# A change to a kernel

A Trainium2 kernel in Tile for eight cores. Each change is traced through the code before it is run; then its result is given, and at the end why.

## The inputs

From the reference program:

~~~python
D_MODEL = 1024
BATCH = 1
SEQ = 1024
DEPTH = 1
CHUNK = 64
QBLK = 128
N_MEM = 256
HEAD_DIM = 64
FOX_HEADS = 8
FOX_W = FOX_HEADS * HEAD_DIM
SWA_HEADS = 8
SWA_KV_HEADS = 2
SWA_Q_W = SWA_HEADS * HEAD_DIM
SWA_KV_W = SWA_KV_HEADS * HEAD_DIM
WINDOW = 128
WINDOW_CHUNKS = WINDOW // CHUNK
MEM_HEADS = 4
MEM_HEAD_DIM = 128
MEM_W = MEM_HEADS * MEM_HEAD_DIM
N_BRANCH = 3
ROPE_THETA = 10000.0
D_FF = ((8 * D_MODEL + 3 * 256 - 1) // (3 * 256)) * 256
EPS = 1e-6
IN_SPLITS = (FOX_W, FOX_W, FOX_W, FOX_HEADS, SWA_Q_W, SWA_KV_W, SWA_KV_W, MEM_W, N_BRANCH * D_MODEL)
D_IN = sum(IN_SPLITS)
kernel_name = 'hybrid_fox_swa_memxattn_gated_block'
_drawn_inputs = setup_float32
def setup_float32(seed: int = 0) -> dict:
    key = jax.random.key(0)
    ks = jax.random.split(key, 20)
    f32 = jnp.float32
    def nrm(k, shape, fan_in):
        return jax.random.normal(k, shape, f32) * (fan_in ** -0.5)
    def gain(k, dim):
        return 1.0 + 0.05 * jax.random.normal(k, (DEPTH, dim), f32)
    return {
        'x': jax.random.normal(ks[0], (BATCH, SEQ, D_MODEL), f32),
        'mem': jax.random.normal(ks[1], (BATCH, N_MEM, D_MODEL), f32),
        'g_mix_pre': gain(ks[2], D_MODEL),
        'g_mix_post': gain(ks[3], D_MODEL),
        'w_in': nrm(ks[4], (DEPTH, D_MODEL, D_IN), D_MODEL),
        'b_fgate': 3.0 + 0.5 * jax.random.normal(ks[5], (DEPTH, FOX_HEADS), f32),
        'b_branch': 0.02 * jax.random.normal(ks[6], (DEPTH, N_BRANCH * D_MODEL), f32),
        'sinks': 0.5 * jax.random.normal(ks[7], (DEPTH, SWA_HEADS), f32),
        'g_mem': gain(ks[8], D_MODEL),
        'w_mem_kv': nrm(ks[9], (DEPTH, D_MODEL, 2 * MEM_W), D_MODEL),
        'w_o_fox': nrm(ks[10], (DEPTH, FOX_W, D_MODEL), FOX_W),
        'w_o_swa': nrm(ks[11], (DEPTH, SWA_Q_W, D_MODEL), SWA_Q_W),
        'w_o_mem': nrm(ks[12], (DEPTH, MEM_W, D_MODEL), MEM_W),
        'w_out': nrm(ks[13], (DEPTH, D_MODEL, D_MODEL), D_MODEL),
        'g_ffn_pre': gain(ks[14], D_MODEL),
        'g_ffn_post': gain(ks[15], D_MODEL),
        'w_ffn_in': nrm(ks[16], (DEPTH, D_MODEL, 2 * D_FF), D_MODEL),
        'w_ffn_out': nrm(ks[17], (DEPTH, D_FF, D_MODEL), D_FF),
    }
def setup_float32(seed=0):
    import zlib
    import numpy as np
    out = dict(_drawn_inputs(seed))
    spreads = {}
    factors = {'b_branch': 8.0, 'sinks': 64.0, 'g_mem': 2.951}
    for name, (base, spread) in spreads.items():
        noise = np.random.default_rng([zlib.crc32(name.encode()), seed]).standard_normal(out[name].shape)
        drawn = base * np.exp(spread * noise) if base else spread * noise
        out[name] = __import__('jax').numpy.asarray(drawn.astype(out[name].dtype))
    for name, factor in factors.items():
        out[name] = (out[name] * factor).astype(out[name].dtype)
    return out
def setup_inputs():
    return {k: jnp.asarray(v).astype(jnp.bfloat16) for k, v in setup_float32(0).items()}
~~~

## The kernel

This version passes the check below. Lines that stand in the diff are not repeated here, as marked.

~~~python
import numpy as np
import ml_dtypes
import concourse.bass as bass
from concourse import mybir
from concourse.kernels.custom_comms.operand import get_peer_info
from concourse.libnrt import PhysicalAddress, logical_to_physical_core_id
bf = mybir.dt.bfloat16
f32 = mybir.dt.float32
A = mybir.ActivationFunctionType
OP = mybir.AluOpType
X = mybir.AxisListType.X
DATA = mybir.DependencyInfo(mybir.DependencyClass.Sync, mybir.DependencyReason.DATA)
G8 = [list(range(8))]
D, S, M, FF = 1024, 1024, 256, 2816
NEG = -1e30
O_FQ, O_FK, O_FV, O_FL, O_SQ, O_SK, O_SV, O_MQ, O_GL = 0, 512, 1024, 1536, 1544, 2056, 2184, 2312, 2824
def input_shard_spec():
    return {"x": (None, ("core_a", "core_b", "hbm"), None)}
def _consts():
    b = np.zeros((128, 512), np.float32)
    b[:, 0:128] = np.eye(128)
    q = np.arange(128)
    b[:, 128:256] = np.where(q[None, :] <= q[:, None], 0.0, NEG)
    b[:, 256:384] = np.where(q[:, None] <= q[None, :], 0.0, NEG)
    for o in (0, 64):
        for i in range(32):
            b[o + 32 + i, 384 + o + i] = -1.0
            b[o + i, 384 + o + 32 + i] = 1.0
    inv = np.float32(10000.0) ** (-np.arange(32, dtype=np.float32) / np.float32(32))
    ang = np.arange(S, dtype=np.float32)[None, :] * inv[:, None].astype(np.float32)
    cs = np.concatenate([np.tile(np.cos(ang), (4, 1)), np.tile(np.sin(ang), (4, 1))], axis=1)
    t = np.zeros((128, 256), np.float32)
    t[:, 0:128] = (q[:, None] <= q[None, :]).astype(np.float32)
    t[:, 128:256] = 1.0
    return b.astype(ml_dtypes.bfloat16), cs.astype(ml_dtypes.bfloat16), t
def kernel(tc, ins, outs):
    nc = tc.nc
    PE, V, ACT, POOL, SP = nc.tensor, nc.vector, nc.scalar, nc.gpsimd, nc.sync
    out = outs[0][0]
    w_in = ins["w_in"][0].rearrange("(k p) c -> p k c", p=128)
    w_mkv = ins["w_mem_kv"][0].rearrange("(k p) c -> p k c", p=128)
    w_out_d = ins["w_out"][0].rearrange("(k p) c -> p k c", p=128)
    w_fi_d = ins["w_ffn_in"][0].rearrange("(k p) c -> p k c", p=128)
    w_fo_d = ins["w_ffn_out"][0].rearrange("(j p) c -> p j c", p=128)
    x_d, mem_d = ins["x"][0], ins["mem"][0]
    cb_np, cs_np, tri_np = _consts()
    cb_d, cs_d, tri_d = nc.inline_tensor(cb_np, "cb"), nc.inline_tensor(cs_np, "cs"), nc.inline_tensor(tri_np, "tri")
    pid = nc.partition_id()
    P = tc.sbuf_pool(name="persist", bufs=1)
    pp = P.__enter__()
    PS = tc.psum_pool(name="psum", bufs=1)
    ps = PS.__enter__()
# ... lines 53 to 65 stand in the diff
    wp = W.__enter__()
    def wt(name, shape, dt=bf):
        return wp.tile(list(shape), dt, name=name, tag=name)
    recv_a = wt("recv_a", [128, 8, 128])
    recv_m = wt("recv_m", [128, 8, 128])
# ... lines 71 to 85 stand in the diff
        return ep.tile(list(shape), dt, name=name, tag=name)
    mb_ = [et(f"memx{b}", [128, D]) for b in range(2)]
    xs_ = [et(f"xs{b}", [128, D]) for b in range(3)]
    junk = [et(f"junk{b}", [128, D]) for b in range(2)]
    wB, wA, cs = et("wB", [128, 8, 128]), et("wA", [128, 8, 128]), et("cs", [128, 2048])
    rA, rB = et("rA", [128, S]), et("rB", [128, S])
    wV, tri = et("wV", [128, 8, 130]), et("tri", [128, 256], f32)
    fq, fk, vf = et("fq", [128, S]), et("fk", [128, S]), et("vf", [128, 8, 65])
    pfs = [et(f"pf{i}", [128, S]) for i in range(3)]
    pTs = [et(f"pT{i}", [128, 8, 128]) for i in range(3)]
    oof, send_f = et("oof", [128, 8, 64]), et("send_f", [64, 8, 128])
    sq, sk, skx = et("sq", [128, S]), et("sk", [128, S]), et("skx", [128, S])
    vs, vsx = et("vs", [128, 8, 65]), et("vsx", [128, 8, 65])
    pw, pwT, oos = et("pw", [128, 8, 128]), et("pwT", [128, 8, 128]), et("oos", [128, 8, 128])
    send_s = et("send_s", [128, 8, 128])
    wMK, wMV, wMQ = et("wMK", [128, 8, 128]), et("wMV", [128, 8, 128]), et("wMQ", [128, 8, 128])
    memT, kmT, vm = et("memT", [128, 8, M]), et("kmT", [128, M]), et("vm", [128, 2, 129])
    mqT, pmq, pm = et("mqT", [128, 512]), et("pmq", [128, 4, M]), et("pm", [128, 2, 4, 128])
    om, send_m = et("om", [128, 4, 128]), et("send_m", [128, 8, 128])
    hs = et("hs", [128, 4, 2, 128])
    hT = [et(f"hT{c}", [128, 8, 2, 128]) for c in range(4)]
    wG, bg, bg32 = et("wG", [128, 8, 384]), et("bg", [128, 3]), et("bg32", [128, 3], f32)
    gz = [et(f"gz{i}", [128, S]) for i in range(3)]
    CC = tc.collective(replica_groups=G8, shared_outs=[t[:] for t in hT] + [recv_a[:], recv_m[:], recv_g[:]], sems=10)
    cc = CC.__enter__()
    *s_h, s_fox, s_swa, s_mem, s_g0, s_g1, s_g2 = cc.sems
    s_gate = (s_g0, s_g1, s_g2)
    kvh, mh, qhalf = pid // 4, pid // 2, pid % 2
    def load_g(i, n):
        SP.dma_start(out=gvec[:, i, :], in_=ins[n][0].rearrange("(k p) -> p k", p=128))
        V.tensor_copy(gv32[:, i, :], gvec[:, i, :])
    SP.dma_start(out=x_own[:], in_=x_d)
    ACT.dma_start(out=cb[:], in_=cb_d[:, :])
    load_g(0, "g_mix_pre")
    for o, c in ((0, O_FQ), (64, O_FK)):
        SP.dma_start(out=wB[:, :, o:o + 64], in_=w_in[:, :, bass.ds(pid * 64 + c, 64)])
    SP.dma_start(out=wA[:, :, 0:64], in_=w_in[:, :, bass.ds(pid * 64 + O_SQ, 64)])
    SP.dma_start(out=wA[:, :, 64:128], in_=w_in[:, :, bass.ds(kvh * 64 + O_SK, 64)])
    POOL.memset(fq[64:67, :], 1.0)
    for t in (vf, vs, vsx):
# ... lines 126 to 135 stand in the diff
    V.tensor_tensor(ms[:], ms2_[:, 0:1], ms2_[:, 1:2], op=OP.add)
    rstd(ms[:], r[:], 1, "x")
    for c in range(2):
        V.tensor_scalar(xs_[0][:, 512 * c:512 * c + 512], x_own[:, 512 * c:512 * c + 512], r[:], None, op0=OP.mult)
    i_h = []
    for c in range(4):
        if c % 2 == 0:
            tp = bank("po"[c // 2], "tp", (128, 4, 128), bf)
        for kk in range(2):
            k = 2 * c + kk
            PE.transpose(tp[:, k % 4, :], xs_[0][:, k * 128:(k + 1) * 128], ident)
        for kk in range(2):
            k = 2 * c + kk
            if k % 2 == 0:
                V.tensor_scalar(hs[:, c, kk, :], tp[:, k % 4, :], gv32[:, 0, k:k + 1], None, op0=OP.mult)
            else:
                ACT.activation(hs[:, c, kk, :], tp[:, k % 4, :], A.Copy, scale=gv32[:, 0, k:k + 1])
        i_h.append(cc.remote_dma_broadcast_einops(hT[c][:], hs[:, c], remote_sem=s_h[c], repeat="R p k f -> S p R k f"))
    for c in range(4):
        cc.wait_inc(s_h[c], i_h[c], acquire=[hT[c][:]])
    def hcols(k, h):
        return hT[k // 2][:, 4 * h:4 * h + 4, k % 2, :]
    first = SP.dma_start(out=wV[:, :, 0:64], in_=w_in[:, :, bass.ds(pid * 64 + O_FV, 64)])
    tc.add_manual_dep(first.ins, cc.last_trigger.ins.name, DATA, reason="sends first")
    with tc.issue_after(first.ins):
        SP.dma_start(out=wV[:, :, 64:128], in_=w_in[:, :, bass.ds(kvh * 64 + O_SV, 64)])
        SP.dma_start(out=wV[:, :, 128:129], in_=w_in[:, :, bass.ds(pid + O_FL, 1)])
        SP.dma_start(out=small[:, 0:1], in_=ins["b_fgate"][0, bass.ds(pid, 1)].partition_broadcast(128))
        SP.dma_start(out=small[:, 1:2], in_=ins["sinks"][0, bass.ds(pid, 1)].partition_broadcast(128))
        for b in range(2):
            SP.dma_start(out=mb_[b][:], in_=mem_d[b * 128:(b + 1) * 128, :])
        load_g(1, "g_mem")
        SP.dma_start(out=cs[:], in_=cs_d[:, :])
        SP.dma_start(out=tri[:], in_=tri_d[:, :])
        SP.dma_start(out=wMK[:], in_=w_mkv[:, :, bass.ds(mh * 128, 128)])
        SP.dma_start(out=wMV[:], in_=w_mkv[:, :, bass.ds(mh * 128 + 512, 128)])
        SP.dma_start(out=wG[:], in_=w_in[:, :, bass.ds(pid * 384 + O_GL, 384)])
        SP.dma_start(out=bg[:], in_=ins["b_branch"][0, bass.ds(pid * 384, 384)].rearrange("(i p) -> p i", p=128))
        SP.dma_start(out=wMQ[:], in_=w_in[:, :, bass.ds(mh * 128 + O_MQ, 128)])
        w_fs, w_m, w_o = wt("w_fs", [128, 8, D]), wt("w_m", [128, 4, D]), wt("w_o", [128, 8, D])
        for h in range(2):
            sl = slice(h * 512, h * 512 + 512)
            SP.dma_start(out=w_fs[0:64, :, sl], in_=ins["w_o_fox"][0].rearrange("(r p) c -> p r c", p=64)[:, :, sl])
# ... lines 179 to 210 stand in the diff
            w, h = (wB, wB, wA, wA)[j], j % 2
            for k in range(2 * c, 2 * c + 2):
                PE.matmul(pqk[j][:], w[:, k, :], hcols(k, h), start=k == 0, stop=k == 7)
    for h in range(2):
        sl = slice(h * 512, h * 512 + 512)
        ACT.activation(fq[0:64, sl], pqk[h][0:64, :], A.Copy, scale=0.125)
        V.tensor_copy(fk[0:64, sl], pqk[h][64:128, :])
    fl = et("fl", [128, 8], f32)
    for g in ((0, 1, 2), (3, 4, 5), (6, 7)):
        n, t0 = len(g), g[0]
        pv = bank("psb"[t0 // 3], "pv", (128, 3, 129))
        for i, t in enumerate(g):
            for k in range(8):
                PE.matmul(pv[:, i, :], hT[k // 2][:, t, k % 2, :], wV[:, k, 0:129], start=k == 0, stop=k == 7)
        V.tensor_scalar(fl[:, t0:t0 + n], pv[:, 0:n, 128], sm32[:, 0:1], None, op0=OP.add)
        V.tensor_copy(vf[:, t0:t0 + n, 0:64], pv[:, 0:n, 0:64])
        ACT.copy(vs[:, t0:t0 + n, 0:64], pv[:, 0:n, 64:128])
    na, ee, ll, lf = (et(n, [128, 8], f32) for n in ("na", "ee", "ll", "lf"))
    V.scalar_tensor_tensor(na[:], fl[:], -1.0, fl[:], op0=OP.mult, op1=OP.min)
    ACT.activation(ee[:], na[:], A.Exp)
    ACT.activation(ll[:], ee[:], A.Ln, bias=1.0)
    V.scalar_tensor_tensor(lf[:], fl[:], 0.0, ll[:], op0=OP.min, op1=OP.subtract)
    pc = bank("p", "pc", (128, 8))
    PE.matmul(pc[:], tri[:, 0:128], lf[:], start=True, stop=False)
    for j in range(1, 8):
        PE.matmul(pc[:, j:8], tri[:, 128:256], lf[:, 0:8 - j], start=False, stop=j == 7)
    ncum, r1, r2 = (et(n, [128, 8], f32) for n in ("ncum", "r1", "r2"))
    ext = et("ext", [128, 8, 3])
    V.tensor_scalar(ncum[:], pc[:], -1.0, None, op0=OP.mult)
    V.tensor_copy(ext[:, :, 0], ncum[:])
    V.tensor_tensor(r1[:], ncum[:], ext[:, :, 0], op=OP.subtract)
    V.tensor_copy(ext[:, :, 1], r1[:])
    V.tensor_tensor(r2[:], r1[:], ext[:, :, 1], op=OP.subtract)
    V.tensor_copy(ext[:, :, 2], r2[:])
    px = bank("p", "px", (128, 8, 128), bf)
# ... lines 246 to 251 stand in the diff
        V.tensor_tensor(rB[:, sl], pqk[2 + h][:], cs[:, 1024 + h * 512:1536 + h * 512], op=OP.mult)
        for o, dst in ((0, sq), (64, sk)):
            pr = bank("bm"[o // 64], "pr")
            PE.matmul(pr[0:64, :], ident[:, o:o + 64], rA[:, sl], start=True, stop=False)
            PE.matmul(pr[0:64, :], perm[:, o:o + 64], rB[:, sl], start=False, stop=True)
            if o == 0:
                ACT.activation(dst[0:64, sl], pr[0:64, :], A.Copy, scale=0.125)
            else:
                ACT.copy(dst[0:64, sl], pr[0:64, :])
    sk4 = sk[0:64, :].rearrange("p (n c) -> p n c", c=128)
    skx4 = skx[0:64, :].rearrange("p (n c) -> p n c", c=128)
    POOL.tensor_copy(skx4[:, :, 0:64], sk4[:, :, 0:64])
    POOL.tensor_copy(skx4[:, 1:8, 64:128], sk4[:, 0:7, 64:128])
    POOL.tensor_copy(skx4[:, 0:1, 64:128], sk4[:, 0:1, 0:64])
    POOL.tensor_copy(vsx[0:64, :, 0:64], vs[0:64, :, 0:64])
    POOL.tensor_copy(vsx[64:128, 1:8, 0:64], vs[64:128, 0:7, 0:64])
    pk = bank("m", "pk", (128, M))
    for k in range(8):
        PE.matmul(pk[:], wMK[:, k, :], memT[:, k, :], start=k == 0, stop=k == 7)
    V.tensor_copy(kmT[:], pk[:])
    pvm = bank("m", "pvm", (128, 2, 128))
    for b in range(2):
        for k in range(8):
            PE.matmul(pvm[:, b, :], memT[:, k, b * 128:(b + 1) * 128], wMV[:, k, :], start=k == 0, stop=k == 7)
    V.tensor_copy(vm[:, :, 0:128], pvm[:])
    pq = bank("m", "pq")
# ... lines 278 to 283 stand in the diff
    es = et("es", [128, 8], f32)
    for h in range(2):
        ss = bank("b", "ss", (128, 4, 128))
        hs_ = slice(4 * h, 4 * h + 4)
        for i in range(4):
            n = 4 * h + i
            PE.matmul(ss[0:64, i, :], sq[0:64, n * 128:n * 128 + 64], skx[0:64, n * 128:(n + 1) * 128], start=True, stop=True)
            PE.matmul(ss[64:128, i, :], sq[0:64, n * 128 + 64:(n + 1) * 128], sk[0:64, n * 128:(n + 1) * 128], start=True, stop=True)
        V.tensor_reduce(nms0[:, hs_], ss[:], axis=X, op=OP.max, negate=True)
        V.tensor_scalar(nms[:, hs_], nms0[:, hs_], nsink[:], None, op0=OP.min)
        for i in range(4):
            n = 4 * h + i
            ACT.activation(pw[:, n, :], ss[:, i, :], A.Exp, bias=nms[:, n:n + 1])
        ACT.activation(es[:, hs_], nms[:, hs_], A.Exp, bias=sm32[:, 1:2])
        ptw = bank("b", "ptw", (128, 4, 128), bf)
        for i in range(4):
            PE.transpose(ptw[:, i, :], pw[:, 4 * h + i, :], ident)
        V.tensor_copy(pwT[:, hs_, :], ptw[:])
        po = bank("b", "pos", (128, 4, 65))
        for i in range(4):
            n = 4 * h + i
            if n == 0:
                PE.matmul(po[0:64, i, :], pwT[0:64, 0, 0:64], vsx[0:64, 0, :], start=True, stop=True)
            else:
                PE.matmul(po[0:64, i, :], pwT[:, n, 0:64], vsx[:, n, :], start=True, stop=True)
            PE.matmul(po[64:128, i, :], pwT[:, n, 64:128], vs[:, n, :], start=True, stop=True)
        dn, rd = et(f"dns{h}", [128, 4, 1], f32), et(f"rds{h}", [128, 4, 1], f32)
        V.tensor_tensor(dn[:], po[:, :, 64:65], es[:, hs_].unsqueeze(2), op=OP.add)
        V.reciprocal(rd[:], dn[:])
        V.tensor_tensor(oos[:, hs_, 64:128], po[:, :, 0:64], rd[:].to_broadcast([128, 4, 64]), op=OP.mult)
        pt2 = bank("b", "pt2s", (128, 4, 128), bf)
        for b in range(4):
            PE.transpose(pt2[64:128, b, :], oos[:, 4 * h + b, 64:128], ident)
        V.tensor_copy(send_s[64:128, hs_, :], pt2[64:128, :, :])
    i_swa = cc.remote_dma_broadcast_einops(recv_a[64:128], send_s[64:128], remote_sem=s_swa, rearrange="R p S f -> S p R f")
    nmm = et("nmm", [128, 4], f32)
    for g in range(2):
        sm = bank("m", "sm", (128, 2, M))
        for i in range(2):
            b = 2 * g + i
            PE.matmul(sm[:, i, :], mqT[:, b * 128:(b + 1) * 128], kmT[:], start=True, stop=True)
# ... lines 325 to 331 stand in the diff
                PE.transpose(ptm[:, j, i, :], pmq[:, 2 * g + i, j * 128:(j + 1) * 128], ident)
        V.tensor_copy(pm[:, :, 2 * g:2 * g + 2, :], ptm[:])
        po = bank("m", "pom", (128, 2, 129))
        for i in range(2):
            for j in range(2):
                PE.matmul(po[:, i, :], pm[:, j, 2 * g + i, :], vm[:, j, :], start=j == 0, stop=j == 1)
        rd = et(f"rdm{g}", [128, 2, 1], f32)
        V.reciprocal(rd[:], po[:, :, 128:129])
        V.tensor_tensor(om[:, 2 * g:2 * g + 2, :], po[:, :, 0:128], rd[:].to_broadcast([128, 2, 128]), op=OP.mult)
    pt_ = bank("m", "pt_", (128, 4, 128), bf)
    for b in range(4):
        PE.transpose(pt_[:, b, :], om[:, b, :], ident)
    V.tensor_copy(send_m[:, bass.ds(qhalf * 4, 4), :], pt_[:])
    i_mem = cc.remote_dma_broadcast_einops(recv_m[:], send_m[:], remote_sem=s_mem, rearrange="R p S f -> S p R f")
    i_gate = []
    with tc.high_priority(offset=-1200):
        for i in range(3):
            for h in range(2):
                sl = slice(h * 512, h * 512 + 512)
# ... lines 351 to 357 stand in the diff
    for h in (1, 0):
        for b in (3, 2, 1, 0):
            i = 4 * h + b
            w = (i + 1) * 128
            pf, pT = pfs[nb % 3], pTs[nb % 3]
            nb += 1
            scs = []
            for c in range(0, w, 512):
                c1 = min(w, c + 512)
                last = c1 == w
                sc = bank("s", "sc")
                PE.matmul(sc[:, 0:c1 - c], fq[0:67, i * 128:(i + 1) * 128], fk[0:67, c:c1], start=True, stop=not last)
                if last:
                    PE.matmul(sc[:, i * 128 - c:w - c], ident, maskq, start=False, stop=True)
                V.tensor_reduce(nmf[:, i:i + 1] if last else nmf0[:, i:i + 1], sc[:, 0:c1 - c], axis=X, op=OP.max, negate=True)
                scs.append((sc, c, c1))
# ... lines 374 to 380 stand in the diff
            if i % 2:
                V.tensor_copy(pT[:, 0:i + 1, :], pp_[:, 0:i + 1, :])
            else:
                ACT.copy(pT[:, 0:i + 1, :], pp_[:, 0:i + 1, :])
            po = bank("o", "pof", (128, 65))
            for j in range(i + 1):
                PE.matmul(po[:], pT[:, j, :], vf[:, j, :], start=j == 0, stop=j == i)
            rd = et(f"rdf{i}", [128, 1], f32)
            V.reciprocal(rd[:], po[:, 64:65])
            V.tensor_scalar(oof[:, i, :], po[:, 0:64], rd[:], None, op0=OP.mult)
        pt2 = bank("o", "pt2", (128, 4, 128), bf)
        for b in range(4):
            PE.transpose(pt2[0:64, b, :], oof[:, 4 * h + b, :], ident)
        V.tensor_copy(send_f[:, 4 * h:4 * h + 4, :], pt2[0:64, :, :])
    i_fox = cc.remote_dma_broadcast_einops(recv_a[0:64], send_f[:], remote_sem=s_fox, rearrange="R p S f -> S p R f")
    EP.__exit__(None, None, None)
    FP = tc.sbuf_pool(name="late", bufs=1, reuse_waits="tile")
    fp = FP.__enter__()
    def lt(name, shape, dt=bf):
        return fp.tile(list(shape), dt, name=name, tag=name)
    recent = []
    def paced(out, in_):
        d = SP.dma_start(out=out, in_=in_)
        if len(recent) >= 3:
            tc.add_manual_dep(d.ins, recent[-3].ins.name, DATA, reason="pacing")
        recent.append(d)
    wfi = []
    for g in range(11):
        t = lt(f"wfi{g}", [128, 8, 2, 256])
        for kh in range(2):
            for ac in range(2):
# ... lines 412 to 477 stand in the diff
    rp = RP.__enter__()
    def rt(name, shape, dt=bf):
# ... lines 480 to 541 stand in the diff
    PS.__exit__(None, None, None)
    P.__exit__(None, None, None)
~~~

## The check

Each version is built for the chip and then run in the instruction-level simulator with its race detector on. The run must end, and the outputs must be finite and agree with the reference within bounds. A version can fail by a data race, a semaphore race, a deadlock, NaN or inf, wrong values, a read of memory that it has not written, or a refusal by the build. The simulator fills memory that was never written with NaN and refuses most reads of bytes that still belong to an earlier tile. Tile gives a tile its slot at its first write; tiles of one tag take their slots in the order in which the code first writes them, while other ready work may be reordered; a deadlock over slots is found when the kernel is built.

## Change 1, to the kernel above

~~~diff
--- before.py
+++ after.py
@@ -53,13 +53,6 @@
     BUFS = {"s": 3, "p": 1, "o": 1, "b": 1, "m": 1, "g": 1}
     def bank(tag, name, shape=(128, 512), dt=f32):
         return ps.tile(list(shape), dt, name=name, tag=tag, bufs=BUFS[tag])
-    class after:
-        def __init__(self, ins):
-            self.c = tc.issue_after(getattr(ins, "ins", ins))
-        def __enter__(self):
-            return self.c.__enter__()
-        def __exit__(self, *a):
-            return self.c.__exit__(*a)
     def pt(name, shape, dt=bf):
         return pp.tile(list(shape), dt, name=name, tag=name)
     W = tc.sbuf_pool(name="wo", bufs=1, side="right")
@@ -71,15 +64,15 @@
     recv_g = wt("recv_g", [128, 8, 3, 128])
     cb = pt("cb", [128, 512])
     ident, maskq, perm = cb[:, 0:128], cb[:, 128:256], cb[:, 384:512]
-    eps, lnhalf = pt("eps", [128, 1], f32), pt("lnhalf", [128, 1], f32)
+    eps, ones = pt("eps", [128, 1], f32), pt("ones", [128, 128])
     V.memset(eps[:], 1e-6)
-    V.memset(lnhalf[:], float(np.log(0.5)))
+    V.memset(ones[:], 1.0 / 1024)
     ACT.preload_act_table_set("natural_log_exp_and_others")
-    gvec = pt("gvec", [128, 3, 8])
-    gv32 = pt("gv32", [128, 3, 8], f32)
+    gvec = pt("gvec", [128, 5, 8])
+    gv32 = pt("gv32", [128, 5, 8], f32)
     small, sm32 = pt("small", [128, 2]), pt("sm32", [128, 2], f32)
     x_own = pt("x_own", [128, D])
-    gp = pt("gp", [128, 2, D])
+    xT = pt("xT", [128, 8, 128])
     EP = tc.sbuf_pool(name="early", bufs=1)
     ep = EP.__enter__()
     def et(name, shape, dt=bf):
@@ -126,10 +119,10 @@
         POOL.memset(t[:, :, 64:65], 1.0)
     POOL.memset(vm[:, :, 128:129], 1.0)
     POOL.memset(send_m[:], 0.0)
-    def rstd(src, dst, n, name, bias=0.0):
+    def rstd(src, dst, n, name):
         l = pp.tile([128, n], f32, name="lr" + name, tag="lr", bufs=4)
         ACT.activation(l[:], src, A.Ln, bias=eps[:])
-        return ACT.activation(dst, l[:], A.Exp, scale=-0.5, bias=bias)
+        return ACT.activation(dst, l[:], A.Exp, scale=-0.5)
     ms2_, ms, r = et("msx2", [128, 2], f32), et("msx", [128, 1], f32), et("rx", [128, 1], f32)
     ACT.activation(junk[0][:, 0:512], x_own[:, 0:512], A.Square, scale=1.0 / 32, accum_out=ms2_[:, 0:1])
     V.tensor_tensor_reduce(junk[1][:, 512:1024], x_own[:, 512:1024], x_own[:, 512:1024], 1.0 / 1024, 0.0, OP.mult, OP.add, ms2_[:, 1:2])
@@ -179,32 +172,12 @@
             SP.dma_start(out=w_fs[64:128, :, sl], in_=ins["w_o_swa"][0].rearrange("(r p) c -> p r c", p=64)[:, :, sl])
             SP.dma_start(out=w_m[:, :, sl], in_=ins["w_o_mem"][0].rearrange("(r p) c -> p r c", p=128)[:, :, sl])
         load_g(2, "g_ffn_pre")
-        SP.dma_start(out=gp[:, 0, :], in_=ins["g_mix_post"][0].partition_broadcast(128))
-        SP.dma_start(out=gp[:, 1, :], in_=ins["g_ffn_post"][0].partition_broadcast(128))
+        load_g(3, "g_mix_post")
+        load_g(4, "g_ffn_post")
         for k in range(0, 8, 2):
             SP.dma_start(out=w_o[:, k:k + 2, :], in_=w_out_d[:, k:k + 2, :])
     V.tensor_copy(sm32[:], small[:])
-    V.tensor_copy(bg32[:], bg[:])
-    msm, rm_ = et("msm", [128, 2], f32), et("rmm", [128, 2], f32)
-    for b in range(2):
-        if b == 0:
-            ACT.activation(junk[1][:], mb_[b][:], A.Square, scale=1.0 / 32, accum_out=msm[:, b:b + 1])
-        else:
-            V.tensor_tensor_reduce(junk[0][:], mb_[b][:], mb_[b][:], 1.0 / 1024, 0.0, OP.mult, OP.add, msm[:, b:b + 1])
-    rstd(msm[:], rm_[:], 2, "m")
-    for b in range(2):
-        V.tensor_scalar(xs_[1 + b][:], mb_[b][:], rm_[:, b:b + 1], None, op0=OP.mult)
-    for g in range(2):
-        tp = bank("bm"[g], "tpm", (128, 4, M), bf)
-        for b in range(2):
-            for k in range(4):
-                PE.transpose(tp[:, k, b * 128:(b + 1) * 128], xs_[1 + b][:, (4 * g + k) * 128:(4 * g + k + 1) * 128], ident)
-        for kk in range(4):
-            k = 4 * g + kk
-            if k % 2 == 0:
-                V.tensor_scalar(memT[:, k, :], tp[:, kk, :], gv32[:, 1, k:k + 1], None, op0=OP.mult)
-            else:
-                ACT.activation(memT[:, k, :], tp[:, kk, :], A.Copy, scale=gv32[:, 1, k:k + 1])
+    V.tensor_scalar(bg32[:], bg[:], -1.0, None, op0=OP.mult)
     pqk = [bank(t, "pqk") for t in "ssgo"]
     for c in range(4):
         for j in range(4):
@@ -246,6 +219,26 @@
     for t in range(8):
         PE.transpose(px[0:3, t, :], ext[:, t, :], ident)
     V.tensor_copy(fk[64:67, :], px[0:3, :, :].rearrange("p t c -> p (t c)"))
+    msm, rm_ = et("msm", [128, 2], f32), et("rmm", [128, 2], f32)
+    for b in range(2):
+        if b == 0:
+            ACT.activation(junk[1][:], mb_[b][:], A.Square, scale=1.0 / 32, accum_out=msm[:, b:b + 1])
+        else:
+            V.tensor_tensor_reduce(junk[0][:], mb_[b][:], mb_[b][:], 1.0 / 1024, 0.0, OP.mult, OP.add, msm[:, b:b + 1])
+    rstd(msm[:], rm_[:], 2, "m")
+    for b in range(2):
+        V.tensor_scalar(xs_[1 + b][:], mb_[b][:], rm_[:, b:b + 1], None, op0=OP.mult)
+    for g in range(2):
+        tp = bank("bm"[g], "tpm", (128, 4, M), bf)
+        for b in range(2):
+            for k in range(4):
+                PE.transpose(tp[:, k, b * 128:(b + 1) * 128], xs_[1 + b][:, (4 * g + k) * 128:(4 * g + k + 1) * 128], ident)
+        for kk in range(4):
+            k = 4 * g + kk
+            if k % 2 == 0:
+                V.tensor_scalar(memT[:, k, :], tp[:, kk, :], gv32[:, 1, k:k + 1], None, op0=OP.mult)
+            else:
+                ACT.activation(memT[:, k, :], tp[:, kk, :], A.Copy, scale=gv32[:, 1, k:k + 1])
     for h in range(2):
         sl = slice(h * 512, h * 512 + 512)
         V.tensor_tensor(rA[:, sl], pqk[2 + h][:], cs[:, sl], op=OP.mult)
@@ -278,6 +271,10 @@
     for k in range(8):
         PE.matmul(pq[:], wMQ[:, k, :], hT[k // 2][:, bass.ds(qhalf * 4, 4), k % 2, :], start=k == 0, stop=k == 7)
     ACT.activation(mqT[:], pq[:], A.Copy, scale=128.0 ** -0.5)
+    tp = bank("g", "tpx", (128, 8, 128), bf)
+    for k in range(8):
+        PE.transpose(tp[:, k, :], x_own[:, k * 128:(k + 1) * 128], ident)
+    ACT.copy(xT[:], tp[:])
     nms0, nms = et("nms0", [128, 8], f32), et("nms", [128, 8], f32)
     nsink = et("nsink", [128, 1], f32)
     V.tensor_scalar(nsink[:], sm32[:, 1:2], -1.0, None, op0=OP.mult)
@@ -325,7 +322,7 @@
         V.tensor_reduce(nmm[:, 2 * g:2 * g + 2], sm[:], axis=X, op=OP.max, negate=True)
         for i in range(2):
             b = 2 * g + i
-            last_exp = ACT.activation(pmq[:, b, :], sm[:, i, :], A.Exp, bias=nmm[:, b:b + 1])
+            ACT.activation(pmq[:, b, :], sm[:, i, :], A.Exp, bias=nmm[:, b:b + 1])
         ptm = bank("m", "ptm", (128, 2, 2, 128), bf)
         for i in range(2):
             for j in range(2):
@@ -351,7 +348,11 @@
                 pg = bank("g", "pg")
                 for k in range(8):
                     PE.matmul(pg[:], wG[:, k, i * 128:(i + 1) * 128], hcols(k, h), start=k == 0, stop=k == 7)
-                V.tensor_scalar(gz[i][:, sl], pg[:], bg32[:, i:i + 1], 0.5, op0=OP.add, op1=OP.mult)
+                ge = ep.tile([128, 512], f32, name="ge", tag="ge", bufs=2)
+                ACT.activation(ge[:], pg[:], A.Exp, bias=bg32[:, i:i + 1], scale=-1.0)
+                POOL.tensor_scalar(ge[:], ge[:], 1.0, None, op0=OP.add)
+                with nc.allow_low_precision(reason="a gate in bf16"):
+                    V.reciprocal(gz[i][:, sl], ge[:])
             i_gate.append(cc.remote_dma_broadcast_einops(recv_g[:, :, i, :], gz[i][:], remote_sem=s_gate[i], rearrange="R p (S f) -> S p R f"))
     nmf, nmf0 = et("nmf", [128, 8], f32), et("nmf0", [128, 8], f32)
     nb = 0
@@ -374,7 +375,7 @@
             if h == 1:
                 V.tensor_tensor(nmf[:, i:i + 1], nmf[:, i:i + 1], nmf0[:, i:i + 1], op=OP.min)
             for sc, c, c1 in scs:
-                fox_exp = ACT.activation(pf[:, c:c1], sc[:, 0:c1 - c], A.Exp, bias=nmf[:, i:i + 1])
+                ACT.activation(pf[:, c:c1], sc[:, 0:c1 - c], A.Exp, bias=nmf[:, i:i + 1])
             pp_ = bank("p", "ptp", (128, 8, 128), bf)
             for j in range(i + 1):
                 PE.transpose(pp_[:, j, :], pf[:, j * 128:(j + 1) * 128], ident)
@@ -412,66 +413,84 @@
                 paced(t[:, 4 * kh:4 * kh + 4, ac, :], w_fi_d[:, 4 * kh:4 * kh + 4, ac * FF + g * 256:ac * FF + g * 256 + 256])
         wfi.append(t)
     wfo = []
-    for g in range(11):
-        t = lt(f"wfo{g}", [128, 2, D])
+    def load_wfo(pool, g):
+        t = pool.tile([128, 2, D], bf, name=f"wfo{g}", tag=f"wfo{g}")
         for j in range(2):
             paced(t[:, j, :], w_fo_d[:, 2 * g + j, :])
         wfo.append(t)
+    tmp_tiles = dict(tm=8, lr=2, rr=2)
+    def tm(name, shape=(128, 8, 64), dt=bf):
+        tag = {64: "rr" if dt == bf else "lr", 8: "tm"}[shape[1]]
+        return fp.tile(list(shape), dt, name=name, tag=tag, bufs=tmp_tiles[tag])
+    x1b_ = [lt(f"x1b{h}", [128, 8, 64]) for h in range(2)]
+    x1 = [lt(f"x1f{h}", [128, 8, 64], f32) for h in range(2)]
+    h2T = [lt(f"h2T{h}", [128, 8, 64]) for h in range(2)]
+    for g in range(8):
+        load_wfo(fp, g)
     cc.wait_inc(s_mem, i_mem, acquire=[recv_m[:]])
     cc.wait_inc(s_fox, i_fox, acquire=[recv_a[0:64]])
     cc.wait_inc(s_swa, i_swa, acquire=[recv_a[64:128]])
     for i in range(3):
         cc.wait_inc(s_gate[i], i_gate[i], acquire=[recv_g[:, :, i, :]])
+    HC = [slice(0, 64), slice(64, 128)]
     rm = wt("rm", [128, 4, 1, 128])
     V.tensor_copy(rm[:], recv_m[:].rearrange("p (h two) f -> p h two f", two=2)[:, :, bass.ds(pid // 4, 1), :])
-    with after(fox_exp):
-        ld = ACT.preload_act_table_set("exp_and_others")
-    T = recv_g[:].rearrange("p r i f -> p (r i) f")
-    with after(ld):
-        for i in range(3):
-            last_tanh = ACT.activation(recv_g[:, :, i, :], recv_g[:, :, i, :], A.Tanh)
-    with after(last_tanh):
-        ld = ACT.preload_act_table_set("natural_log_exp_and_others")
-    mT = wt("mT", [128, 8, 128])
-    for g in range(2):
-        ys = [bank(("sss", "bmg")[g][i], f"y{i}", (128, 4, 128)) for i in range(3)]
-        for d in range(4):
-            c = slice((4 * g + d) * 128, (4 * g + d + 1) * 128)
-            for r in range(8):
-                PE.matmul(ys[0][:, d, :], w_fs[0:64, r, c], recv_a[0:64, r, :], start=r == 0, stop=r == 7)
-                PE.matmul(ys[1][:, d, :], w_fs[64:128, r, c], recv_a[64:128, r, :], start=r == 0, stop=r == 7)
-        for d in range(4):
-            c = slice((4 * g + d) * 128, (4 * g + d + 1) * 128)
-            for h in range(4):
-                PE.matmul(ys[2][:, d, :], w_m[:, h, c], rm[:, h, 0, :], start=h == 0, stop=h == 3)
-        ts = []
-        for i in range(3):
-            t = wp.tile([128, 4, 128], bf, name="mt", tag="mt", bufs=4)
-            V.scalar_tensor_tensor(t[:], T[:, 8 * i + 4 * g:8 * i + 4 * g + 4, :], 1.0, ys[i][:], op0=OP.add, op1=OP.mult)
-            ts.append(t)
-        t = wp.tile([128, 4, 128], bf, name="mt", tag="mt", bufs=4)
-        V.tensor_tensor(t[:], ts[0][:], ts[1][:], op=OP.add)
-        V.tensor_tensor(mT[:, 4 * g:4 * g + 4, :], t[:], ts[2][:], op=OP.add)
-    def post_norm(accs, base, gi, tmp, dst, name):
-        ms = pt("pms" + name, [128, 2], f32)
-        for n in range(2):
-            junk = pp.tile([128, 512], bf, name="pj", tag="pj", bufs=2)
-            ACT.activation(junk[:], accs[n][:], A.Square, scale=0.5 / 32, accum_out=ms[:, n:n + 1])
-        m1, r = pt("pm1" + name, [128, 1], f32), pt("pr" + name, [128, 1], f32)
-        V.tensor_tensor(m1[:], ms[:, 0:1], ms[:, 1:2], op=OP.add)
-        rstd(m1[:], r[:], 1, name, lnhalf[:])
-        for n in range(2):
-            sl = slice(n * 512, n * 512 + 512)
-            t = tmp[:, sl]
-            V.scalar_tensor_tensor(t, accs[n][:], r[:], gp[:, gi, sl], op0=OP.mult, op1=OP.mult)
-            V.tensor_tensor(dst[:, sl], t, base[:, sl], op=OP.add)
-    mix = [bank(t, "mix") for t in "po"]
-    for n in range(2):
-        for k in range(8):
-            PE.matmul(mix[n][:], mT[:, k, :], w_o[:, k, n * 512:(n + 1) * 512], start=k == 0, stop=k == 7)
-    x1 = pt("x1", [128, D], f32)
-    with after(ld):
-        post_norm(mix, x_own, 0, x1, x1, "a")
+    eg = recv_g[:].rearrange("p r i f -> p (r i) f")
+    mT = [wt(f"mT{h}", [128, 8, 64]) for h in range(2)]
+    for h in range(2):
+        ys = [bank(("sss", "bmg")[h][i], f"y{i}", (128, 8, 64)) for i in range(3)]
+        for d in range(8):
+            c = slice(d * 128, (d + 1) * 128)
+            for i in range(4):
+                PE.matmul(ys[2][:, d, :], w_m[:, i, c], rm[:, i, 0, HC[h]], start=i == 0, stop=i == 3)
+        for g in range(2):
+            for d in range(4 * g, 4 * g + 4):
+                c = slice(d * 128, (d + 1) * 128)
+                for r in range(8):
+                    PE.matmul(ys[0][:, d, :], w_fs[0:64, r, c], recv_a[0:64, r, HC[h]], start=r == 0, stop=r == 7)
+                    PE.matmul(ys[1][:, d, :], w_fs[64:128, r, c], recv_a[64:128, r, HC[h]], start=r == 0, stop=r == 7)
+            ds_ = slice(4 * g, 4 * g + 4)
+            ts = []
+            for i in (2, 0, 1):
+                t = wp.tile([128, 4, 64], bf, name="mt", tag="mt", bufs=8)
+                V.tensor_tensor(t[:], ys[i][:, ds_, :], eg[:, 8 * i + 4 * g:8 * i + 4 * g + 4, HC[h]], op=OP.mult)
+                ts.append(t)
+            t = wp.tile([128, 4, 64], bf, name="mt", tag="mt", bufs=8)
+            V.tensor_tensor(t[:], ts[0][:], ts[1][:], op=OP.add)
+            V.tensor_tensor(mT[h][:, ds_, :], t[:], ts[2][:], op=OP.add)
+    def bc(ap, n):
+        return ap.unsqueeze(2).to_broadcast([128, n, 64]) if ap.shape[-1] == n else ap.unsqueeze(1).to_broadcast([128, n, 64])
+    def stats(sq, tag, name):
+        st = bank(tag, "st", (128, 64))
+        for d in range(8):
+            PE.matmul(st[:], ones[:], sq[:, d, :], start=d == 0, stop=d == 7)
+        l, r = tm("l" + name, (128, 64), f32), tm("r" + name, (128, 64))
+        ACT.activation(l[:], st[:], A.Ln, bias=eps[:])
+        ACT.activation(r[:], l[:], A.Exp, scale=-0.5)
+        return r
+    def scaled(acc, gi, tag, name):
+        sq, u, t = (tm(n + name) for n in ("sq", "u", "t"))
+        for g in range(2):
+            ds_ = slice(4 * g, 4 * g + 4)
+            ACT.activation(sq[:, ds_, :], acc[:, ds_, :], A.Square)
+            V.tensor_tensor(u[:, ds_, :], acc[:, ds_, :], bc(gv32[:, gi, ds_], 4), op=OP.mult)
+        r = stats(sq, tag, name)
+        V.tensor_tensor(t[:], u[:], bc(r[:], 8), op=OP.mult)
+        return t
+    for h in range(2):
+        mix = bank("po"[h], "mix", (128, 8, 64))
+        for d in range(8):
+            for k in range(8):
+                PE.matmul(mix[:, d, :], w_o[:, k, d * 128:(d + 1) * 128], mT[h][:, k, :], start=k == 0, stop=k == 7)
+        t = scaled(mix, 3, "sb"[h], f"a{h}")
+        x1b, x1f = x1b_[h], x1[h]
+        V.tensor_tensor(x1b[:], t[:], xT[:, :, HC[h]], op=OP.add)
+        POOL.tensor_tensor(x1f[:], t[:], xT[:, :, HC[h]], op=OP.add)
+        sq, u, h2 = tm(f"sqb{h}"), tm(f"ub{h}"), h2T[h]
+        ACT.activation(sq[:], x1b[:], A.Square)
+        V.tensor_tensor(u[:], x1b[:], bc(gv32[:, 2, :], 8), op=OP.mult)
+        r = stats(sq, "sb"[h], f"b{h}")
+        V.tensor_tensor(h2[:], u[:], bc(r[:], 8), op=OP.mult)
     W.__exit__(None, None, None)
     CC.__exit__(None, None, None)
     RP = tc.sbuf_pool(name="rest", bufs=1, side="right", reuse_waits="tile")
@@ -480,62 +499,65 @@
         return rp.tile(list(shape), dt, name=name, tag=name)
     fin = rt("fin", [128, 8, 1024])
     POOL.memset(fin[:], 0.0)
-    CC = tc.collective(replica_groups=G8, shared_outs=[fin[:]], sems=2)
+    CC = tc.collective(replica_groups=G8, shared_outs=[fin[:]], sems=4)
     cc = CC.__enter__()
     s_fin = cc.sems
-    ms2, rr2 = rt("ms2", [128, 1], f32), rt("rr2", [128, 1], f32)
-    h2 = rt("h2", [128, D])
-    ACT.activation(h2[:], x1[:], A.Square, scale=1.0 / 32, accum_out=ms2[:])
-    last = rstd(ms2[:], rr2[:], 1, "b")
-    h2b = rt("h2b", [128, D])
-    V.tensor_scalar(h2b[:], x1[:], rr2[:], None, op0=OP.mult)
-    with after(last):
-        ld = ACT.preload_act_table_set("exp_and_others")
-    h2T = rt("h2T", [128, 8, 128])
-    ph = bank("s", "ph", (128, 8, 128), bf)
-    for k in range(8):
-        PE.transpose(ph[:, k, :], h2b[:, k * 128:(k + 1) * 128], ident)
-    for k in range(8):
-        V.tensor_scalar(h2T[:, k, :], ph[:, k, :], gv32[:, 2, k:k + 1], None, op0=OP.mult)
-    uT = rt("uT", [128, 22, 128])
-    for g in range(11):
-        pu = bank("s", "pu", (128, 2, 2, 128))
-        for ac in range(2):
-            for j in range(2):
-                for k in range(8):
-                    PE.matmul(pu[:, ac, j, :], wfi[g][:, k, ac, j * 128:(j + 1) * 128], h2T[:, k, :], start=k == 0, stop=k == 7)
-        th = rp.tile([128, 2, 128], bf, name="th", tag="th", bufs=3)
-        with after(ld):
-            last = ACT.activation(th[:], pu[:, 0, :, :], A.Tanh, scale=0.5)
-        sl_ = rp.tile([128, 2, 128], f32, name="sl", tag="sl", bufs=3)
-        V.scalar_tensor_tensor(sl_[:], th[:], 1.0, pu[:, 0, :, :], op0=OP.add, op1=OP.mult)
-        V.tensor_tensor(uT[:, 2 * g:2 * g + 2, :], sl_[:], pu[:, 1, :, :], op=OP.mult)
-    with after(last):
-        ld = ACT.preload_act_table_set("natural_log_exp_and_others")
-    yo = [bank(t, "yo") for t in "po"]
-    for j in range(22):
-        for n in range(2):
-            PE.matmul(yo[n][:], uT[:, j, :], wfo[j // 2][:, j % 2, n * 512:(n + 1) * 512], start=j == 0, stop=j == 21)
-    ob = rt("ob", [128, D])
-    yt = rt("yt", [128, D], f32)
-    with after(ld):
-        post_norm(yo, x1, 1, yt, ob, "c")
+    for g in range(8, 11):
+        load_wfo(rp, g)
+    uT = [rt(f"uT{h}", [128, 22, 64]) for h in range(2)]
+    for h in range(2):
+        for j0 in range(0, 22, 4):
+            n = min(4, 22 - j0)
+            pu = bank("s", "pu", (128, 2, 4, 64))
+            for jj in range(n):
+                j = j0 + jj
+                for ac in range(2):
+                    for k in range(8):
+                        PE.matmul(pu[:, ac, jj, :], wfi[j // 2][:, k, ac, (j % 2) * 128:(j % 2 + 1) * 128], h2T[h][:, k, :], start=k == 0, stop=k == 7)
+            e = rp.tile([128, 4, 64], f32, name="e", tag="e", bufs=3)
+            ACT.activation(e[:, 0:n, :], pu[:, 0, 0:n, :], A.Exp, scale=-1.0)
+            p = rp.tile([128, 4, 64], f32, name="p", tag="p", bufs=3)
+            ACT.activation(e[:, 0:n, :], e[:, 0:n, :], A.Identity, bias=1.0)
+            V.reciprocal(e[:, 0:n, :], e[:, 0:n, :])
+            V.tensor_tensor(p[:, 0:n, :], pu[:, 0, 0:n, :], e[:, 0:n, :], op=OP.mult)
+            V.tensor_tensor(uT[h][:, j0:j0 + n, :], p[:, 0:n, :], pu[:, 1, 0:n, :], op=OP.mult)
     def core(rank, arm):
         return PhysicalAddress.from_phys(logical_to_physical_core_id(arm.logical - arm.logical % 8 + rank, arm.node_id_4), node_id=arm.node_id_4)
-    for arm in tc.SwitchCoreId([mybir.EngineType.Pool]):
-        rank = arm.logical % 8
-        peer = get_peer_info(arm.pa, core(0, arm))
-        for n in range(2):
-            sl = slice(n * 512, n * 512 + 512)
-            cc.remote_dma(fin[:, rank, sl], ob[:, sl], remote_sem=s_fin[n], pid=peer.peer_pid, routing_id=peer.peer_routing_id, dma_engine_mask=peer.peer_dma_mask)
-        if rank == 0:
-            got = sum(bin(get_peer_info(core(r, arm), arm.pa).peer_dma_mask).count("1") for r in range(8))
-            for n in range(2):
-                cc.wait_inc(s_fin[n], got, acquire=[fin[:, :, n * 512:n * 512 + 512]])
-    for n in range(2):
-        sl = slice(n * 512, n * 512 + 512)
-        for q in range(2):
-            SP.dma_start(out=out[:, sl].rearrange("(r p) f -> p r f", p=128)[:, 4 * q:4 * q + 4], in_=fin[:, 4 * q:4 * q + 4, sl])
+    yos = []
+    for h in range(2):
+        yo = bank("po"[h], "yo", (128, 8, 64))
+        for d in range(8):
+            for j in range(22):
+                PE.matmul(yo[:, d, :], wfo[j // 2][:, j % 2, d * 128:(d + 1) * 128], uT[h][:, j, :], start=j == 0, stop=j == 21)
+        yos.append(yo)
+    ob = rt("ob", [128, D])
+    for h in range(2):
+        t = scaled(yos[h], 4, "sb"[h], f"c{h}")
+        x2 = rt(f"x2{h}", [128, 8, 64])
+        po = bank("mg"[h], "pob", (128, 8, 128), bf)
+        for g in range(2):
+            ds_ = slice(4 * g, 4 * g + 4)
+            V.tensor_tensor(x2[:, ds_, :], t[:, ds_, :], x1[h][:, ds_, :], op=OP.add)
+            for d in range(4 * g, 4 * g + 4):
+                PE.transpose(po[HC[h], d, :], x2[:, d, :], ident)
+            o, i_ = ob[HC[h], 512 * g:512 * g + 512], po[HC[h], ds_, :].rearrange("p d c -> p (d c)")
+            if g == 0:
+                ACT.copy(o, i_)
+            else:
+                V.tensor_copy(o, i_)
+        for arm in tc.SwitchCoreId([mybir.EngineType.Pool]):
+            rank = arm.logical % 8
+            peer = get_peer_info(arm.pa, core(0, arm))
+            for g in range(2):
+                sl = slice(g * 512, g * 512 + 512)
+                cc.remote_dma(fin[HC[h], rank, sl], ob[HC[h], sl], remote_sem=s_fin[2 * h + g], pid=peer.peer_pid, routing_id=peer.peer_routing_id, dma_engine_mask=peer.peer_dma_mask)
+            if rank == 0:
+                got = sum(bin(get_peer_info(core(r, arm), arm.pa).peer_dma_mask).count("1") for r in range(8))
+                for g in range(2):
+                    cc.wait_inc(s_fin[2 * h + g], got, acquire=[fin[HC[h], :, g * 512:g * 512 + 512]])
+        for g in range(2):
+            sl = slice(g * 512, g * 512 + 512)
+            SP.dma_start(out=out[:, sl].rearrange("(r p) f -> p r f", p=128)[HC[h]], in_=fin[HC[h], :, sl])
     CC.__exit__(None, None, None)
     RP.__exit__(None, None, None)
     FP.__exit__(None, None, None)
~~~

### Trace

1. Hunks in order.
   - `after` goes.
   - `lnhalf` becomes `ones` [128,128] bf16; `gvec`/`gv32` grow to 5 rows; `gp` becomes `xT`.
   - `rstd` loses its bias.
   - `load_g(3)` and `load_g(4)` replace the two `gp` loads; `bg32` is negated.
   - The memory normalisation (tags b, m) moves behind the `fk[64:67]` copy.
   - `tpx` (tag g) fills `xT`.
   - The gate becomes Exp, add, reciprocal through `ge` (bufs 2).
   - `wfo` splits 8 in `fp`, 3 in `rp`; the tail runs transposed, in halves of 64 tokens; `fin` gets 4 semaphores and two `SwitchCoreId` passes.

2. Removed names: are `after`, `lnhalf`, `last_exp`, `fox_exp`, `gp` or `T` still read? Their uses stood in the removed tail lines; the new tail names none of them. `rstd` is now called with four arguments for "x" and "m" only, which fits its signature.

3. Moved block. `memT` is first read by `PE.matmul(pk[:], wMK[:, k, :], memT[:, k, :]`, which still follows the block. Tags: `pqk` holds s, s, g, o; `pv` takes p, s, b; `pc` and `px` take p; then `tpm` takes b and m. The `pv` in b is released by its three copies, none of which needs `memT`. The `pr` tiles on b and m follow `tpm` and wait for the memT evacuations. No cycle arises.

4. `tpx`: (128,8,128) bf16 is 2048 B, one bank. Tag g was held by `pqk[2]`, freed by the rope multiplies before it in the code; `pg` follows and needs g after `ACT.copy(xT[:], tp[:])`. `x_own` was loaded at the start. The eight transposes have unit step and even runs, so each element lands at its own address.

5. Gate. `func(scale*in+bias)` with scale -1 and bias `-bg` gives exp(-(z+b)); then +1 and a reciprocal give the sigmoid. Formerly tanh+1 was twice a sigmoid of z, and a 0.5 in `post_norm` undid that; both are gone together. POOL touches only `ge` in SBUF, and ACT alone reads `pg`. The bf16 reciprocal sits in `allow_low_precision`. `ge` costs 2*2048 B in the early pool, whose tiles total roughly 118 KB, far from the limit.

6. Space in the tail.
   - `fp`: wfi 11*8192=90112, wfo 8*4096=32768, tm 8*1024=8192, lr 512, rr 256, x1b 2048, x1 4096, h2T 2048: 140032.
   - `wp`: 2048+2048+6144+16384+8192+16384+1024, mt 8*512=4096, mT 2048: 58368.
   - Persist: about 5.9 KB.
   - Sum: about 204.3 KB in decimal, against about 208 KiB, so about 8.5 KB remain. The old version needed more, since `gp`, `x1` and `pj` lay in persist.
   - `rp`: fin 16384, wfo 12288, uT 5632, e and p 6144, ob 2048, x2 2048: 44544, below the 58368 that `wp` leaves.

7. Combination. For h=0, `ys` are three s banks, each (128,8,64) fp32 = 2048 B; h=1 uses b, m, g. Does one group's start spoil another in the bank? For d=0 the chain r=0..7 into `ys[0][:,0,:]` ends before d=1 starts, and the interleaved `ys[1]` lies in another bank. As the Trainium skill's PSUM page states, `first_mm` clears bits and not data, so finished columns keep their sums. With g=1 matmuls following g=0 reads in the same bank, Tile serialises the two engines. Row tiles 0-63 and 64-127 write different banks.

8. Gate index: `eg` flattens (r i), so chunk 3r+i is gate column block 0..23, and branch i, half g uses 8i+4g..+4. For i=2, g=1 that is 20..23, the last. `mt` makes four tiles per (h, g), 16 in all on 8 slots; the fifth group waits on tiles already read.

9. `tm` helper. (128,8,64) gives key 8, tag tm; (128,64) gives key 64, rr for bf16 and lr for fp32. First-write order is sq, u, t, sqb, ub per half: 10, then 6 more, on 8 slots. The ninth (`sqb1`) waits on tiles of h=0 whose readers precede it. `t` of h=0 is read by V and POOL, neither waiting on h=1. rr and lr turn over in the same order.

10. `bc` and `stats`. `gv32[:, gi, ds_]` has last dim 4 = n, so it broadcasts over tokens; `r` has last dim 64, not 8, so it broadcasts over d. `ones` = 1/1024 is exact in bf16; eight matmuls sum 1024 squares into every partition, giving the mean of squares. Each V multiply has at most one PSUM tensor. Is `gv32` written before rows 2, 3, 4 are read? `load_g` 2, 3 and 4 all copy into it earlier.

11. Banks after that: `mix` in p and o; `st` in s and b, where b was `ys[0]` of h=1, freed by its products. `yo` reuses p and o once `mix` has been read by Square and u. `pob` uses m and g. All waits point backwards.

12. FFN. j0=0,4,..,20; the last trip has n=2 and j=20,21, so `wfi[10]` and `wfo[10]` are the maxima. `pu` (128,2,4,64) is 2048 B. e=exp(-a), Identity +1, reciprocal, times a, times b: silu(a)*b. The skill lists identity as filler in every table set, and Exp, Ln and Square already ran under the loaded one. Only columns 0:n are read, all written.

13. Late `wfo` 8..10 sit over old `wp` bytes. `rp` has `reuse_waits="tile"`, and the loads wait on PE and V work that precedes them and needs no later SP load. Pacing points back three loads.

14. Output. `PE.transpose(po[HC[h], d, :], x2[:, d, :], ident)` turns [128,64] into 64 partitions starting at 0 or 64, a legal column tile. ACT and V read only `po[HC[h]]`, both halves of d written by then; ACT's read of the g=0 half is serialised against PE's g=1 transposes.

15. Semaphores. Indices 2h+g run over 0..3, one pair per half, each waited for once with `got`; no two sends share one. Can rank 0's wait at h=0 block others? Other ranks send without waiting, and rank 0 sends before it waits. `acquire` covers `fin[HC[h], :, ...]`, exactly what the following SP store reads; h=1 sends touch other partitions. How `remote_dma` spreads 64 partitions over its mask is not printed, though a 64-partition broadcast already occurs.

16. Precision: bf16 `u`, `r` and `t` add rounding of a fraction of a percent, modest beside a bf16 output. No fault was found. The riskiest new access is the split send into `fin`, closed by `cc.wait_inc(s_fin[2 * h + g], got, acquire=[fin[HC[h], ...` with its own semaphore per quarter. A pass is expected.

Verdict before the run: it passes the check (chance of passing: 80 in 100).

### Result

The version passed the check.

## Why change 1 passed

A near version was refused by the build:

~~~text
ValueError: Not accumulating in float32! This might be a precision bug. Fix or silence `with nc.allow_low_precision(reason=...):`
~~~

From that version to this one:

~~~diff
--- before.py
+++ after.py
@@ -352,5 +352,6 @@
                 ACT.activation(ge[:], pg[:], A.Exp, bias=bg32[:, i:i + 1], scale=-1.0)
                 POOL.tensor_scalar(ge[:], ge[:], 1.0, None, op0=OP.add)
-                V.reciprocal(gz[i][:, sl], ge[:])
+                with nc.allow_low_precision(reason="a gate in bf16"):
+                    V.reciprocal(gz[i][:, sl], ge[:])
             i_gate.append(cc.remote_dma_broadcast_einops(recv_g[:, :, i, :], gz[i][:], remote_sem=s_gate[i], rearrange="R p (S f) -> S p R f"))
     nmf, nmf0 = et("nmf", [128, 8], f32), et("nmf0", [128, 8], f32)
~~~

The near version differs in one place. `V.reciprocal(gz[i][:, sl], ge[:])` stood without its guard, and the build refused it with "Not accumulating in float32! This might be a precision bug." `ge` is f32 and `gz` is bf16, so this reciprocal writes a narrow result. The message itself gives the remedy, and `with nc.allow_low_precision(reason="a gate in bf16"):` applies it. The FFN's `V.reciprocal(e[:, 0:n, :], e[:, 0:n, :])` stays in f32 and has no guard. The rule comes from the message.

The gate's values hold as well. `bg32` is now `-bg`, so Exp with `scale=-1.0` gives exp(-(z+b)). Adding 1 and taking the reciprocal gives the sigmoid. The former factor of two and its compensation in `post_norm` leave together.

The other delicate place is the split send into `fin`. Each (h, g) quarter has its own `s_fin[2 * h + g]`. `acquire=[fin[HC[h], :, g * 512:g * 512 + 512]]` names exactly the bytes that the following store on SP reads. `cc.wait_inc` executes nothing by default; it makes that store on rank 0 wait for the count `got`. `fin` is therefore not read before the pieces land. The run passed in the simulator; a chip run is not run.

The trace in hindsight. Step 5 decided it by naming the guard and checking the gate's algebra; step 15 closed the send.

Step 2, "Their uses stood in the removed tail lines": `last_exp` was only assigned and has no printed use.

Step 8, "the fifth group waits": two halves times two `g` make four groups of four `mt` tiles on 8 slots, so the third group is the first to reuse slots.

Step 14, "both halves of d written by then": at g=0 `ACT.copy` runs after d 0 to 3 only, and it reads just those through `ds_`.

Step 15, "no two sends share one": this holds only among one core's sends. For each quarter the sends of all eight ranks count on the same semaphore of rank 0, which is why `got` sums over `range(8)`.

Step 15 left open how `remote_dma` spreads 64 partitions, and step 16 guessed at the rounding; the pass settles both for this check.

To carry over. When a gate is rewritten to end in `V.reciprocal` with a bf16 output, check that it sits inside `nc.allow_low_precision`, and check the bias sign and any factor of two that the old form carried.
